# A change to a kernel

A Trainium2 kernel in raw Bass. Each change is traced through the code before it is run; then its result is given, and at the end why.

## The inputs

From the reference program:

~~~python
D_MODEL = 1024
BATCH = 1
SEQ = 256
DEPTH = 2
GRID_W = 64
CTX_LEN = 256
N_MIXERS = 2
N_A_LAYERS = (DEPTH + N_MIXERS - 1) // N_MIXERS
N_B_LAYERS = DEPTH // N_MIXERS
DN_ALPHA = (2.0 * DEPTH) ** 0.25
DN_BETA = (8.0 * DEPTH) ** -0.25
LN_EPS = 1e-5
CHUNK = 128
ROWS_PER_CHUNK = CHUNK // GRID_W
A_WIDTH = D_MODEL
A_HEADS = 8
A_GROUP = A_WIDTH // A_HEADS
GLA_HEADS = 4
GLA_DK = D_MODEL // 2 // GLA_HEADS
GLA_DV = D_MODEL // GLA_HEADS
GLA_QK = GLA_HEADS * GLA_DK
GLA_V = GLA_HEADS * GLA_DV
GLA_GATE_RANK = 16
GLA_TAU = 16.0
GLA_CHUNK = 64
GLA_IN = 2 * GLA_QK + 2 * GLA_V + 2 * GLA_GATE_RANK
PEER_HEADS = 8
PEER_NKEYS = 128
PEER_EXPERTS = PEER_NKEYS * PEER_NKEYS
PEER_QDIM = 128
PEER_HALF = PEER_QDIM // 2
PEER_TOPK = 16
PEER_BLOCK = 128
HEAD_DIM = 64
MIX_WIDTH = D_MODEL
SB_WIDTH = MIX_WIDTH // 2
SB_HEADS = SB_WIDTH // HEAD_DIM
SSM_WIDTH = MIX_WIDTH - SB_WIDTH
SSM_GROUP = 16
SSM_GROUPS = SSM_WIDTH // SSM_GROUP
SSM_STATE = 64
DSA_KV_HEADS = 4
def setup_inputs(seed=0):
    out = dict(first_inputs(seed))
    for name, value in second_inputs(seed + 1).items():
        if name != "x":
            out[name + "_2"] = value
    return out
def setup_inputs(seed=0):
    import zlib
    import numpy as np
    out = dict(_drawn_inputs(seed))
    spreads = {}
    factors = {'ctx': 3.944,
     'c_ctx': 4.432,
     'b_mod': 3.514,
     'a_norm_g': 32.374,
     'a_norm_b': 35.355,
     'a_b_s': 31.085,
     'b_w_gate': 3.197,
     'b_gate_bias': 8.0,
     'b_gn_g': 54.287,
     'ssm_log_dt_2': 47.056,
     'ssm_lam_re_2': 64.0,
     'ssm_lam_im_2': 54.936,
     'ssm_b_re_2': 64.0,
     'ssm_b_im_2': 52.264,
     'ssm_c_re_2': 64.0,
     'ssm_c_im_2': 64.0,
     'ssm_b_glu_2': 49.284}
    for name, (base, spread) in spreads.items():
        noise = np.random.default_rng([zlib.crc32(name.encode()), seed]).standard_normal(out[name].shape)
        drawn = base * np.exp(spread * noise) if base else spread * noise
        out[name] = __import__('jax').numpy.asarray(drawn.astype(out[name].dtype))
    for name, factor in factors.items():
        out[name] = (out[name] * factor).astype(out[name].dtype)
    return out
~~~

## The kernel

This version passes the check below. Parts that the changes do not touch are left out, as marked.

~~~python
from contextlib import ExitStack
import concourse.bass as bass
from concourse import mybir
F32 = mybir.dt.float32
I32 = mybir.dt.int32
U32 = mybir.dt.uint32
ALU = mybir.AluOpType
ACT = mybir.ActivationFunctionType
AX = mybir.AxisListType.X
EPS = 1e-5
ALPHA = 4.0 ** 0.25
# ... lines 12 to 17 stand in the diff
    def free(self, *tokens):
        for sem, value in tokens:
            if self.seen.get(sem, 0) < value:
                self.eng.wait_ge(sem, value)
                self.seen[sem] = value
        return self.eng
    def at(self, *tokens):
        return self.free(*tokens, (self.sem, self.n))
# ... lines 26 to 31 stand in the diff
class Ring:
    def __init__(self, views, sems):
        self.views, self.sems = views, sems
        self.n = len(views)
        self.turn = 0
        self.count = [0] * self.n
        self.readers = [()] * self.n
    def take(self):
        s = self.turn
        self.turn = (s + 1) % self.n
        assert self.readers[s] is not None
        r, self.readers[s] = self.readers[s], None
        return s, self.views[s], r
    def loaded(self, s, ins):
        ins.then_inc(self.sems[s], 16)
        self.count[s] += 16
        return (self.sems[s], self.count[s])
    def release(self, s, *tokens):
        self.readers[s] = tokens
def program(nc, A, out, parts=("mod0", "mix0", "peer0", "mod1", "mix1", "peer1", "sb", "mlp0", "dsa", "mlp1")):
    ctx = ExitStack()
    def sb(name, shape, dt=F32):
        return ctx.enter_context(nc.sbuf_tensor(name, shape, dt))
    def sem(name):
        return ctx.enter_context(nc.semaphore(name))
    PE = Engine(nc.tensor, sem("s_pe"))
    V = Engine(nc.vector, sem("s_v"))
# ... lines 59 to 64 stand in the diff
    BIG = sb("BIG", [128, 16384])
    WRt = sb("WR", [128, 5, 2048])
# ... lines 67 to 73 stand in the diff
    WR = Ring([WRt[:, i, :] for i in range(5)], [sem(f"s_w{i}") for i in range(5)])
    BC = Ring([BCt[:, i, :] for i in range(5)], [sem(f"s_b{i}") for i in range(5)])
    GR = Ring([GRt[:, i, :] for i in range(NG)], [sem(f"s_g{i}") for i in range(NG)])
    ident = sb("ident", [128, 128])
    ones = sb("ones", [128, 128])
    iota16 = sb("iota16", [128, 16])
    kbd = sb("kbd", [128, 256])
    stat = sb("stat", [128, 4, 12])
    mv = sb("mv", [128, 4, 2])
    sd = sb("sd", [128, 4])
    rs = sb("rs", [128, 4])
    tmp = sb("tmp", [128, 512])
    scT = sb("scT", [128, 8, 2])
    scS = sb("scS", [128, 8, 2])
    mrow = sb("mrow", [2, 2, 512])
# ... lines 89 to 103 stand in the diff
    modd = nc.dram_tensor("modd", (2, 2, 6144), F32, kind="Internal").ap()
    def load_once(dst, src, *tokens):
        s = sem(f"s_one{one_loads[0]}")
        one_loads[0] += 1
        D.free(*tokens).dma_start(dst, src).then_inc(s, 16)
        return (s, 16)
    def everyone():
        return (PE.last(), V.last(), S.last(), G.last())
    def barrier():
        t = everyone()
        for e in (PE, V, S, G):
            e.free(*t)
        return t
# ... lines 117 to 122 stand in the diff
        _, a, b = src.shape
        view = view[0:p, 0:a * b].rearrange("p (a b) -> p a b", a=a)
        t = WR.loaded(s, D.free(*readers).dma_start(view, src))
        return s, view, t
    def load_slab(w, n0, n, p=128, kts=8):
        wv = w.rearrange("(k p) n -> p k n", p=p)
        return [load_w(wv[:, k:k + 4, n0:n0 + n], p) for k in range(0, kts, 4)]
    def group(dst, pairs, *tokens):
        e = PE.free(*tokens)
        last = len(pairs) - 1
        for j, (lhs, rhs, *tk) in enumerate(pairs):
            PE.free(*tk)
            mm = e.matmul(dst, lhs, rhs, start=(j == 0), stop=(j == last))
        return PE.done(mm)
    def release_w(slots, t):
        for s, _, _ in slots:
            WR.release(s, t)
# ... lines 140 to 146 left out
    def cols_proj(slab, cols, rhs, n, evac, *tokens):
        for name, c0, m in cols:
            s, ps, readers = PS.take()
            t = group(ps[0:m, 0:n], [(slab[k // 4][1][:, k % 4, c0:c0 + m], rhs(k), slab[k // 4][2])
                                     for k in range(4 * len(slab))], *readers, *tokens)
            PS.release(s, evac(name, ps[0:m, 0:n], t))
        release_w(slab, t)
    flip = [0]
    def copy_out(dst, src, t, *tokens):
        flip[0] ^= 1
        if flip[0]:
            return S.done(S.free(t, *tokens).activation(dst, src, ACT.Copy))
        return V.done(V.free(t, *tokens).tensor_copy(dst, src))
    def to_HT(src, blks, *tokens):
        done = []
        for b in blks:
            for g in range(2):
                s, ps, readers = PS.take()
                e = PE.free(*readers, *tokens)
                for j in range(4):
                    k = 4 * g + j
                    mm = e.transpose(ps[:, j * 128:(j + 1) * 128], src[:, b, k * 128:(k + 1) * 128], ident[:, :])
                t = PE.done(mm)
                t = copy_out(HT[:, 4 * g:4 * g + 4, b * 128:(b + 1) * 128],
                             ps.rearrange("p (a b) -> p a b", a=4), t)
                PS.release(s, t)
                done.append(t)
        return done
    def normalize(src, dst, i, n, *tokens):
        w = min(n, 512)
        for j in range(n // w):
            V.done(V.at(*tokens).bn_stats(stat[:, i, 6 * j:6 * j + 6], src[:, j * w:(j + 1) * w]))
        V.done(V.at().bn_aggr(mv[:, i, :], stat[:, i, 0:6 * (n // w)]))
        t = V.done(V.at().tensor_scalar(mv[:, i, 1:2], mv[:, i, 1:2], EPS, None, ALU.add))
        t = S.done(S.at(t).activation(sd[:, i:i + 1], mv[:, i, 1:2], ACT.Sqrt))
        V.done(V.at(t).reciprocal(rs[:, i:i + 1], sd[:, i:i + 1]))
        return V.done(V.at().tensor_scalar(dst, src, mv[:, i, 0:1], rs[:, i:i + 1], ALU.subtract, ALU.mult))
    def layer_norm(pairs, g_row, b_row, *tokens):
        sg, gv, tg = load_bc(g_row)
        sb_, bv, tb = load_bc(b_row)
        for i, (src, dst) in enumerate(pairs):
            normalize(src, dst, i % 4, 1024, *tokens)
            V.done(V.at(tg).tensor_tensor(dst, dst, gv, ALU.mult))
            t = V.done(V.at(tb).tensor_tensor(dst, dst, bv, ALU.add))
        BC.release(sg, t)
        BC.release(sb_, t)
        return t
    def residual(b, n0, ps, t, gate=None):
        xs = X[:, b, n0:n0 + 512]
        if gate is None:
            return V.done(V.at(t).scalar_tensor_tensor(xs, xs, ALPHA, ps, ALU.mult, ALU.add))
        view, tg = gate
        t = V.done(V.at(t, tg).tensor_tensor(tmp[:, :], ps, view[:, n0:n0 + 512], ALU.mult))
        return V.done(V.at(t).scalar_tensor_tensor(xs, xs, ALPHA, tmp[:, :], ALU.mult, ALU.add)), t
    streams = {0: 0, 1: 0, 2: 1, 3: 1}
# ... lines 202 to 214 stand in the diff
            BC.release(s1, t)
            BC.release(s2, t)
        return t
    t_x = []
    xv = A["x"][0].rearrange("(b p) d -> p b d", p=128)
    cv = A["ctx"][0].rearrange("(b p) d -> p b d", p=128)
    t_x.append(load_once(X[:, 0:2, :], xv))
    t_x.append(load_once(X[:, 2:4, :], cv))
    t_sc = load_once(scT[:, :, :], A["cT"])
    G.done(G.at().memset(ones[:, :], 1.0))
    t_ones = G.last()
    G.done(G.at().affine_select(out=ident[:, :], in_=ones[:, :], compare_op=ALU.is_equal, fill=0.0, base=0,
                                pattern=[[-1, 128]], channel_multiplier=1))
    G.done(G.at().iota(iota16[:, :], pattern=[[1, 16]], base=0, channel_multiplier=0,
# ... lines 229 to 252 stand in the diff
        t_h = to_HT(H, blks, t)
        U = BIG[:, 0:4096].rearrange("p (b n) -> p b n", b=4)
        Vv = BIG[:, 4096:8192].rearrange("p (b n) -> p b n", b=4)
        bs = small[:, 0:8]
        t_bs = load_once(bs, A["a_b_sT"])
        t_w = []
        for n in (2, 3, 0, 1):
            slab = load_slab(A["a_w_in"][0], n * 512, 512)
            dst = (U, Vv)[n // 2]
            def evac(b, ps, t):
                return S.done(S.free(t).activation(dst[:, b, (n % 2) * 512:(n % 2) * 512 + 512], ps,
# ... lines 264 to 270 stand in the diff
                s, ps, readers = PS.take()
                e = PE.free(t_v, wst, *readers)
                for j in range(4):
                    h = 4 * hh + j
                    mm = e.matmul(ps[:, j * 128:(j + 1) * 128], wsv[:, h, :], Vv[:, b, h * 128:(h + 1) * 128],
                                  start=True, stop=True)
                t = PE.done(mm)
                for j in range(4):
                    h = 4 * hh + j
                    us = U[:, b, h * 128:(h + 1) * 128]
                    t2 = V.done(V.at(t, t_bs).scalar_tensor_tensor(us, ps[:, j * 128:(j + 1) * 128], bs[:, h:h + 1],
                                                                   us, ALU.add, ALU.mult))
# ... lines 283 to 293 stand in the diff
                _, view, tg = gates[streams[b]]
                return residual(b, n * 512, ps, t, (view, tg))[1]
# ... lines 296 to 434 stand in the diff
        tri = [SC[:, 0:128], SC[:, 128:256]]
        glT = SC[0:17, 256:1280].rearrange("p (j t) -> p j t", j=2)
        q_ = BIG[:, 0:1024].rearrange("p (h t) -> p h t", h=4)
        k_ = BIG[:, 1024:3072].rearrange("p (h t) -> p h t", h=4)
        v_ = BIG[:, 3072:7168].rearrange("p (b n) -> p b n", b=4)
        bT = BIG[:, 7168:11264].rearrange("p (u t) -> p u t", u=8)
        o = 11264
        EB, EN = BIG[:, o:o + 256], BIG[:, o + 256:o + 512]
        KD = BIG[:, o + 512:o + 1024]
        QI, KI = BIG[:, o + 1024:o + 1280], BIG[:, o + 1280:o + 1536]
        QP = BIG[:, o + 1536:o + 2048].rearrange("p (a b t) -> p a b t", a=2, b=2)
# ... lines 446 to 448 left out
        wgt = BIG[0:17, o:o + 1024].rearrange("p (j n) -> p j n", j=2)
        r_ = H[:, 0:2, :]
        G.done(G.at().affine_select(out=tri[0], in_=ones[:, :], compare_op=ALU.is_ge, fill=0.0, base=0,
                                    pattern=[[1, 128]], channel_multiplier=-1))
        G.done(G.at().memset(SC[0:64, 64:128], 0.0))
        G.done(G.at().affine_select(out=tri[1], in_=ones[:, :], compare_op=ALU.is_ge, fill=0.0, base=0,
                                    pattern=[[-1, 128]], channel_multiplier=1))
        G.done(G.at().memset(SC[64:128, 128:192], 0.0))
        G.done(G.at().memset(SC[0:32, 256:1280], 1.0))
        G.done(G.at().memset(ATT[:, :, :, :], 0.0))
        G.done(G.at().memset(BIG[:, o + 1536:o + 3072], 0.0))
        t_g = G.last()
        t_wg = [load_once(wgt[0:16, :, :], A["b_w_gate"][0].rearrange("j r d -> r j d")),
                load_once(wgt[16:17, :, :], A["b_gate_bias"])]
        t = modulated(1, 0, 1, range(4))
        t_h = to_HT(H, range(4), t)
        barrier()
        w = A["b_w_in"][0]
        def to(dst):
            return lambda name, ps, t: copy_out(dst(name), ps, t)
        slab = load_slab(w, 0, 512)
        cols_proj(slab, [(h, h * 128, 128) for h in range(4)], lambda k: HT[:, k, 0:256], 256,
                  to(lambda h: q_[:, h, :]), *t_h)
        slab = load_slab(w, 512, 512)
        cols_proj(slab, [(h, h * 128, 128) for h in range(4)], lambda k: HT[:, k, :], 512,
                  to(lambda h: k_[:, h, :]), *t_h)
        wv = w.rearrange("(k p) n -> p k n", p=128)
        slab = [load_w(wv[:, k:k + 4, 3072:3104]) for k in (0, 4)]
        cols_proj(slab, [(j, j * 16, 16) for j in range(2)], lambda k: HT[:, k, :], 512,
                  lambda j, ps, t: S.done(S.free(t, t_g).activation(glT[0:16, j, :], ps, ACT.Copy)), *t_h)
        t_gl = S.last()
        for n in range(2):
            slab = load_slab(w, 1024 + n * 512, 512)
# ... lines 482 to 489 left out
        for b in range(4):
            gt = H[:, 2 + b % 2, :]
            for j in range(2):
# ... lines 493 to 503 left out
                for h in range(4):
                    mm = e.matmul(ps[:, h * 128:(h + 1) * 128], gs[:, h * 128:(h + 1) * 128], tri[j],
# ... lines 506 to 511 left out
        barrier()
        Y = H[:, 2:4, :]
        s_turn = 0
        s_read = {}
        for h in range(4):
            so, po, readers = PO.take()
            PE.free(*readers)
            first = [True, True]
            for j in range(2):
                bt = bT[:, 4 * j + h, :]
                b3 = bt.rearrange("p (c t) -> p c t", t=64)
                end = 63 if j == 0 else 0
# ... lines 524 to 537 left out
                for a in range(2):
                    t_q = V.done(V.at().tensor_copy(QP[:, a, :, a * 64:a * 64 + 64], q3[:, :, a * 64:a * 64 + 64]))
                s, ps, readers = PS.take()
                e = PE.free(t_kd, *readers)
                for b in range(4):
                    mm = e.transpose(ps[:, b * 128:(b + 1) * 128], KD[:, b * 128:(b + 1) * 128], ident[:, :])
# ... lines 544 to 550 left out
                for b in range(2):
                    mm = e.matmul(ps[:, b * 128:(b + 1) * 128], KI[:, b * 128:(b + 1) * 128],
# ... lines 553 to 559 left out
                def acc(b, lhs, rhs, last=False):
                    mm = e.matmul(po[:, b, 0:256], lhs, rhs, start=first[b], stop=last)
# ... lines 562 to 570 left out
                for n, (b, a) in enumerate(order):
# ... lines 572 to 580 left out
                    nt = (s_turn + 1) % 4
# ... lines 582 to 585 left out
                    else:
                        c = 2 * b + a
                        t_st = V.done(V.at(t, t_dc, *w_).scalar_tensor_tensor(new, st, dc[:, c:c + 1], ps[:, 0:256],
                                                                              ALU.mult, ALU.add))
                    PS.release(s, t_st)
                    st, s_turn = new, nt
# ... lines 592 to 600 left out
        t_h = to_HT(Y, range(2), t, PE.last())
        mixer_out(A["b_w_out"][0], 1, range(2), t_h)
    def sb_ssm():
        barrier()
        t_h = to_HT(X, range(2))
# ... lines 606 to 611 left out
        uT = H[:, 1, :].rearrange("p (c t) -> p c t", c=4)
# ... lines 613 to 616 left out
        G.done(G.at().affine_select(out=strict, in_=ones[:, :], compare_op=ALU.is_gt, fill=0.0, base=0,
                                    pattern=[[-1, 128]], channel_multiplier=1))
# ... lines 619 to 623 left out
        slab = load_slab(w, 0, 512)
        cols_proj(slab, [(h, h * 64, 64) for h in range(8)], hT, 256, lambda h, ps, t: copy_out(q_[:, h, :], ps, t), *t_h)
        slab = load_slab(w, 512, 512)
        cols_proj(slab, [(h, h * 64, 64) for h in range(8)], hT, 256, lambda h, ps, t: copy_out(k_[:, h, :], ps, t), *t_h)
        slab = load_slab(w, 1024, 512)
        rows_proj(slab, lambda k, b: HT[:, k, b * 128:(b + 1) * 128], range(2), 512,
                  lambda b, ps, t: copy_out(v_[:, b, :], ps, t), *t_h)
        slab = load_slab(w, 1536, 512)
        cols_proj(slab, [(c, c * 128, 128) for c in range(4)], hT, 256, lambda c, ps, t: copy_out(uT[:, c, :], ps, t), *t_h)
        t_p = (V.last(), S.last())
        for h in range(8):
            s, ps, readers = PS.take()
            e = PE.free(*t_p, *readers)
            for sbk in range(2):
                mm = e.matmul(ps[:, sbk * 256:(sbk + 1) * 256], k_[:, h, sbk * 128:(sbk + 1) * 128], q_[:, h, :],
# ... lines 639 to 644 left out
        S.done(S.at().activation(nn, nn, ACT.Exp, scale=-1.0))
# ... lines 646 to 650 left out
        for h in range(8):
            s, ps, readers = PS.take()
            PE.free(t_n, *readers)
            nh = NN[:, h, :]
            group(ps[:, 0:256], [(strict, nh[:, 0:256]), (ones[:, :], nh[:, 256:512])])
            t = group(ps[:, 256:512], [(strict, nh[:, 256:512])])
            t = V.done(V.free(t).tensor_tensor(LL[:, h, :], LL[:, h, :], ps, ALU.add))
            PS.release(s, t)
        t = S.done(S.at(t).activation(ll, ll, ACT.Exp))
        t_w = V.done(V.at(t).tensor_tensor(LL, LL, m8, ALU.mult))
        AO = q_
        for h in range(8):
            s, ps, readers = PS.take()
            PE.free(t_w, *readers)
            t = group(ps[0:64, 0:256], [(v_[:, b, h * 64:(h + 1) * 64], LL[:, h, b * 256:(b + 1) * 256])
                                        for b in range(2)])
            PS.release(s, S.done(S.free(t).activation(AO[:, h, :], ps[0:64, 0:256], ACT.Copy)))
        barrier()
        c_ = sb("s5c", [128, 14, 16])
        cl = [c_[:, i, :] for i in range(14)]
        t_l = [load_once(cl[0], A["ldt"], *everyone()), load_once(cl[1], A["lre"]), load_once(cl[2], A["lim"])]
        dT = sb("s5d", [128, 4])
        bglu = sb("bglu", [128, 4])
        t_d = load_once(dT[:, :], A["s5dT"])
        t_bg = load_once(bglu[:, :], A["bgluT"])
        def vt(o, a, b, op):
            return V.done(V.at().tensor_tensor(o, a, b, op))
        def vs(o, a, s1, s2, o1, o2=None):
            if o2 is None:
                return V.done(V.at().tensor_scalar(o, a, s1, None, o1))
            return V.done(V.at().tensor_scalar(o, a, s1, s2, o1, o2))
        dt, lr, li, ar, ai, cr, ci, den, x0, x1, x2, x3 = cl[0:12]
        t = S.done(S.at(*t_l).activation(dt, dt, ACT.Exp))
        V.free(t)
        t = vt(x0, lr, dt, ALU.mult)
        t = S.done(S.at(t).activation(x0, x0, ACT.Exp))
        V.free(t)
        vt(x1, li, dt, ALU.mult)
        vs(x2, x1, 1.0 / TWO_PI, 12582912.0, ALU.mult, ALU.add)
        vs(x2, x2, -12582912.0, None, ALU.add)
# ... lines 691 to 717 left out
        t1 = BIG[:, 8192:8448]
        t2 = BIG[:, 8448:8704]
# ... lines 720 to 734 left out
        PW = BIG[:, 8704:9216].rearrange("p (i t j) -> p i t j", i=2, t=16)
        V.done(V.at().tensor_copy(PW[:, 0, 0, :], ar))
        V.done(V.at().tensor_copy(PW[:, 1, 0, :], ai))
        for n in range(1, 16):
            pr, pi = PW[:, 0, n - 1, :], PW[:, 1, n - 1, :]
# ... lines 740 to 779 left out
        slab = load_slab(A["ssm_w_glu_2"][0], 0, 512, kts=4)
        def evac(c, ps, t):
            return S.done(S.free(t, t_bg).activation(zT[:, c, :], ps, ACT.Sigmoid, bias=bglu[:, c:c + 1]))
# ... lines 783 to 796 left out
    def mlp(l):
        barrier()
        t_h = to_HT(X, range(2))
        F = BIG[:, 0:8192].rearrange("p (f t) -> p f t", f=32)
# ... lines 801 to 803 left out
            def evac(f, ps, t):
                sr, rl, rr = RL.take()
                t = S.done(S.free(t, *rr).activation(rl, ps, ACT.Relu))
                t2 = V.done(V.free(t).tensor_tensor(F[:, f, :], rl, rl, ALU.mult))
                RL.release(sr, t2)
                return t
# ... lines 810 to 832 left out
    def dsa():
        barrier()
        t_h = to_HT(X, range(2))
# ... lines 836 to 842 left out
        work = BIG[:, 8704:9216]
# ... lines 844 to 861 left out
        slab = [load_w(wv[:, k:k + 4, 1536:1832]) for k in (0, 4)]
# ... lines 863 to 870 left out
        for b in range(2):
            sc = score[:, b * 256:(b + 1) * 256]
# ... lines 873 to 883 left out
        slab = load_slab(w, 1024, 512)
# ... lines 885 to 899 left out
        for b in range(2):
            sc = score[:, b * 256:(b + 1) * 256]
# ... lines 902 to 909 left out
        for h in range(16):
# ... lines 911 to 923 left out
            for b in range(2):
                t = S.done(S.at(t).activation(lg3[:, b, :], lg3[:, b, :], ACT.Exp, bias=c[:, b:b + 1],
                                              accum_out=z[:, b:b + 1]))
# ... lines 927 to 930 left out
            for b in range(2):
                for sk in range(2):
                    mm = e.transpose(ps[:, sk * 256 + b * 128:sk * 256 + b * 128 + 128],
# ... lines 934 to 941 left out
            t = group(ps[0:64, 0:256], [(v_[:, sk, kv * 64:(kv + 1) * 64], pt[:, sk * 256:(sk + 1) * 256])
                                        for sk in range(2)], t, *readers)
            PT.release(sp_, t)
            PS.release(s, S.done(S.free(t).activation(OT[:, h, :], ps[0:64, 0:256], ACT.Copy)))
        t_o = S.last()
        wo = A["dsa_w_out_2"][0]
        for n in range(2):
            slab = load_slab(wo, n * 512, 512, p=64, kts=16)
            rows_proj(slab, lambda k, b: OT[:, k, b * 128:(b + 1) * 128], range(2), 512,
                      lambda b, ps, t: residual(b, n * 512, ps, t), t_o)
        layer_norm([(X[:, b, :], X[:, b, :]) for b in range(2)], A["ln_mix_g_2"][1], A["ln_mix_b_2"][1])
    V.free(*t_x)
    PE.free(*t_x)
    t_silu = ()
    if "mod0" in parts or "mod1" in parts:
# ... lines 957 to 969 stand in the diff
        peer(1, [0, 1])
    if "sb" in parts:
        sb_ssm()
    if "mlp0" in parts:
        mlp(0)
    if "dsa" in parts:
        dsa()
    if "mlp1" in parts:
        mlp(1)
    s_out = sem("s_out")
    D.free(V.last()).dma_start(out[0].rearrange("(b p) d -> p b d", p=128), X[:, 0:2, :]).then_inc(s_out, 16)
    nc.sync.wait_ge(s_out, 16)
    for i in range(2):
        if ms_count[i]:
            nc.sync.wait_ge(s_ms[i], ms_count[i])
# ... lines 985 to 1035 left out
~~~

## The check

Each version is built for the chip and then run in the instruction-level simulator with its race detector on. The run must end, and the outputs must be finite and agree with the reference within bounds. A version can fail by a data race, a semaphore race, a deadlock, NaN or inf, wrong values, a read of memory that it has not written, or a refusal by the build. The simulator fills memory that was never written with NaN and refuses most reads of bytes that still belong to an earlier tile.

## Change 1, to the kernel above

~~~diff
--- before.py
+++ after.py
@@ -12,6 +12,7 @@
 NEG = -3.0e38
 TWO_PI = 6.283185307179586
 PI = 3.141592653589793
+MARKS = []
 class Engine:
     def __init__(self, eng, sem):
         self.eng, self.sem, self.n, self.seen = eng, sem, 0, {}
@@ -26,6 +27,7 @@
     def done(self, ins):
         ins.then_inc(self.sem, 1)
         self.n += 1
+        self.ins = ins
         return (self.sem, self.n)
     def last(self):
         return (self.sem, self.n)
@@ -59,6 +61,8 @@
     S = Engine(nc.scalar, sem("s_act"))
     G = Engine(nc.gpsimd, sem("s_pool"))
     D = Engine(nc.sync, sem("s_sp"))
+    def mark(label):
+        MARKS.append((label, [(n, e.ins.ins.name) for n, e in (("pe", PE), ("v", V), ("s", S)) if e.n]))
     X = sb("X", [128, 4, 1024])
     H = sb("H", [128, 4, 1024])
     HT = sb("HT", [128, 8, 512])
@@ -67,7 +71,7 @@
     BCt = sb("BC", [128, 5, 1024])
     NG = 12
     GRt = BIG[:, 0:NG * 1024].rearrange("p (s n) -> p s n", s=NG)
-    QT = BIG[:, NG * 1024:16384].rearrange("p (h t) -> p h t", h=8)
+    QT = BIG[:, NG * 1024:16384].rearrange("p (b h t) -> p b h t", b=4, h=8)
     PSt = ctx.enter_context(nc.psum_tensor("PS", [128, 8, 512], F32))
     PS = Ring([PSt[:, i, :] for i in range(4)], [None] * 4)
     PO = Ring([PSt[:, 4 + 2 * i:6 + 2 * i, :] for i in range(2)], [None] * 2)
@@ -89,15 +93,23 @@
     MR = Ring([mrow[:, i, :] for i in range(2)], [sem(f"s_m{i}") for i in range(2)])
     s_ms = [sem(f"s_ms{i}") for i in range(2)]
     ms_count = [0, 0]
+    BRt = sb("BR", [128, 1024])
+    BR = Ring([BRt[32 * i:32 * i + 1, :] for i in range(4)], [sem(f"s_r{i}") for i in range(4)])
     one_loads = [0]
     DG = Ring([sb(f"dg{i}", [128, 128]) for i in range(3)], [None] * 3)
-    V16 = sb("V16", [128, 16, 16])
-    I16 = sb("I16", [128, 16, 16], U32)
-    T16 = sb("T16", [128, 8, 16])
-    P16 = sb("P16", [128, 8, 16], U32)
-    IDX = sb("IDX", [128, 2, 128], I32)
-    WT = sb("WT", [128, 2, 128])
-    ACTV = sb("ACTV", [128, 2, 128])
+    V16 = sb("V16", [128, 2, 16])
+    I16 = sb("I16", [128, 2, 16], U32)
+    I16f = sb("I16f", [128, 2, 16])
+    T16 = sb("T16", [128, 16])
+    P16 = sb("P16", [128, 16], U32)
+    AB = sb("AB", [128, 2, 16], U32)
+    ABf = sb("ABf", [128, 2, 16])
+    SCU = sb("SCU", [128, 2, 256])
+    OH = sb("OH", [128, 2, 16, 16])
+    sums = sb("sums", [128, 2])
+    IDX = sb("IDX", [128, 4, 16], I32)
+    WT = sb("WT", [128, 4, 16])
+    ACTV = sb("ACTV", [128, 4, 16])
     small = sb("small", [128, 8])
     SC = sb("SC", [128, 2048])
     cand = sb("cand", [128, 256])
@@ -117,6 +129,18 @@
     def load_bc(row, *tokens):
         s, view, readers = BC.take()
         t = BC.loaded(s, D.free(*readers, *tokens).dma_start(view, row.partition_broadcast(128)))
+        return s, view, t
+    def spread_bc(row, *tokens):
+        r, line, readers = BR.take()
+        t_r = BR.loaded(r, D.free(*readers, *tokens).dma_start(line, row.unsqueeze(0)))
+        s, view, readers = BC.take()
+        for n in range(2):
+            p, ps, pr = PS.take()
+            t = PE.done(PE.free(t_r, *pr).matmul(ps, ones[32 * r:32 * r + 1, :], line[:, n * 512:(n + 1) * 512],
+                                                 start=True, stop=True))
+            t = S.done(S.free(t, *readers).activation(view[:, n * 512:(n + 1) * 512], ps, ACT.Copy))
+            PS.release(p, t)
+        BR.release(r, PE.last())
         return s, view, t
     def load_w(src, p=128):
         s, view, readers = WR.take()
@@ -202,13 +226,13 @@
     mod_done = {}
     def mod_row(l, j, st):
         return modd[l, st, j * 1024:(j + 1) * 1024]
-    def modulated(l, j_shift, j_scale, blks):
-        for st in (0, 1):
+    def modulated(l, j_shift, j_scale, blks, load=load_bc):
+        for st in (1, 0):
             own = [b for b in blks if streams[b] == st]
             if not own:
                 continue
-            s1, sc_v, t1 = load_bc(mod_row(l, j_scale, st), *mod_done[l])
-            s2, sh_v, t2 = load_bc(mod_row(l, j_shift, st), *mod_done[l])
+            s1, sc_v, t1 = load(mod_row(l, j_scale, st), *mod_done[l, j_scale])
+            s2, sh_v, t2 = load(mod_row(l, j_shift, st), *mod_done[l, j_shift])
             for b in own:
                 V.done(V.at(t1).scalar_tensor_tensor(H[:, b, :], sc_v, 1.0, X[:, b, :], ALU.add, ALU.mult))
                 t = V.done(V.at(t2).tensor_tensor(H[:, b, :], H[:, b, :], sh_v, ALU.add))
@@ -229,24 +253,30 @@
                        allow_small_or_imprecise_dtypes=True))
     t_const = G.done(G.at().memset(kbd[:, :], 0.0))
     barrier()
-    def modulation(l):
+    def modulation(l, first, slabs):
         w = A["w_mod"][l]
-        last = []
-        for n in range(12):
+        for n in range(first, first + slabs):
             slab = load_slab(w, n * 512, 512)
             m, row, readers = MR.take()
             t_b = MR.loaded(m, D.free(*readers).dma_start(
                 row, A["b_mod"][l, n * 512:(n + 1) * 512].partition_broadcast(2)))
             s, ps, readers = PS.take()
-            t = group(ps[0:2, :], [(scS[:, k, :], slab[k // 4][1][:, k % 4, :], slab[k // 4][2])
-                                   for k in range(8)], *readers, *t_silu)
+            e = PE.free(*readers, *t_silu)
+            for k in range(8):
+                PE.free(slab[k // 4][2])
+                mm = e.matmul(ps[0:2, :], scS[:, k, :], slab[k // 4][1][:, k % 4, :], start=(k == 0), stop=(k == 7))
+                if k == 3:
+                    yield
+            t = PE.done(mm)
             release_w(slab, t)
             t = V.done(V.at(t, t_b).tensor_tensor(row, row, ps[0:2, :], ALU.add))
             PS.release(s, t)
             S.free(t).dma_start(modd[l, :, n * 512:(n + 1) * 512], row).then_inc(s_ms[m], 16)
             ms_count[m] += 16
             MR.release(m, (s_ms[m], ms_count[m]))
-        mod_done[l] = [(s_ms[0], ms_count[0]), (s_ms[1], ms_count[1])]
+            yield
+        for j in range(first // 2, (first + slabs) // 2):
+            mod_done[l, j] = ((s_ms[0], ms_count[0]), (s_ms[1], ms_count[1]))
     def chunk_mlp():
         blks = range(4)
         t = modulated(0, 0, 1, blks)
@@ -264,7 +294,11 @@
                                                    ACT.Gelu_apprx_tanh))
             rows_proj(slab, lambda k, b: HT[:, k, b * 128:(b + 1) * 128], blks, 512, evac, *t_h)
         t_u = S.last()
+        mark("proj uv")
         t_v = layer_norm([(Vv[:, b, :], Vv[:, b, :]) for b in blks], A["a_norm_g"][0], A["a_norm_b"][0], t_u)
+        for _ in modulation(0, 4, 8):
+            pass
+        mark("mod b")
         ws, wsv, wst = load_w(A["a_w_sT"])
         for b in blks:
             for hh in range(2):
@@ -283,11 +317,13 @@
                 PS.release(s, t2)
         WR.release(ws, t)
         t_h = to_HT(U, blks, V.last(), PE.last())
+        mark("uT")
         mixer_out(A["a_w_out"][0], 0, blks, t_h)
+        mark("mix out")
     def mixer_out(w, l, blks, t_h):
         gates = {}
         for st in sorted({streams[b] for b in blks}):
-            gates[st] = load_bc(mod_row(l, 2, st), *mod_done[l])
+            gates[st] = load_bc(mod_row(l, 2, st), *mod_done[l, 2])
         for n in range(2):
             slab = load_slab(w, n * 512, 512)
             def evac(b, ps, t):
@@ -296,139 +332,185 @@
             rows_proj(slab, lambda k, b: HT[:, k, b * 128:(b + 1) * 128], blks, 512, evac, *t_h)
         for s, _, _ in gates.values():
             BC.release(s, V.last())
-        layer_norm([(X[:, b, :], X[:, b, :]) for b in blks], A["ln_g"][l, 0], A["ln_b"][l, 0])
-    def peer(l, blks):
-        barrier()
-        t_k = [load_once(kbd[0:64, 0:128], A["keysT"][l, 0], *everyone()),
+    def peer(l, order, more=()):
+        wq = [load_slab(A["p_w_q"][l], n * 512, 512) for n in range(2)]
+        ready = {}
+        t_q = {}
+        units = [(b, h) for b in order for h in range(8)]
+        used = [()] * 4
+        def prepare(b):
+            for r, op in ((A["ln_g"][l, 0], ALU.mult), (A["ln_b"][l, 0], ALU.add)):
+                s, view, t = spread_bc(r)
+                if op == ALU.mult:
+                    normalize(X[:, b, :], X[:, b, :], 0, 1024)
+                    yield
+                BC.release(s, V.done(V.at(t).tensor_tensor(X[:, b, :], X[:, b, :], view, op)))
+                yield
+            t = modulated(l, 3, 4, [b], spread_bc)
+            yield
+            t_h = to_HT(H, [b], t)
+            yield
+            qrow = SC[:, 0:1024]
+            t_sc = V.last()
+            for n in range(2):
+                s, ps, readers = PS.take()
+                t = group(ps, [(HT[:, k, b * 128:(b + 1) * 128], wq[n][k // 4][1][:, k % 4, :], wq[n][k // 4][2])
+                               for k in range(8)], *readers, *t_h)
+                t = S.done(S.free(t, t_sc).activation(qrow[:, n * 512:(n + 1) * 512], ps, ACT.Copy))
+                PS.release(s, t)
+                yield
+                s, ps, readers = PS.take()
+                e = PE.free(t, *readers)
+                for j in range(4):
+                    h = 4 * n + j
+                    mm = e.transpose(ps[:, j * 128:(j + 1) * 128], qrow[:, h * 128:(h + 1) * 128], ident[:, :])
+                t = PE.done(mm)
+                t = S.done(S.free(t).activation(QT[:, b, 4 * n:4 * n + 4, :], ps.rearrange("p (h t) -> p h t", h=4),
+                                                ACT.Copy))
+                PS.release(s, t)
+                yield
+            t_q[b] = t
+        def route(u):
+            b, h = units[u]
+            i = u % 4
+            sc = SCU[:, u % 2, :]
+            s, ps, readers = PS.take()
+            t = PE.done(PE.free(*t_k, t_q[b], *readers).matmul(ps[:, 0:256], QT[:, b, h, :], kbd[:, :],
+                                                               start=True, stop=True))
+            t = S.done(S.free(t, V.last()).activation(sc, ps[:, 0:256], ACT.Copy))
+            PS.release(s, t)
+            yield
+            V.free(t)
+            for r in range(2):
+                scr = sc[:, r * 128:(r + 1) * 128]
+                V.done(V.at().max(V16[:, r, 0:8], scr))
+                V.done(V.at().max_index(I16[:, r, 0:8], V16[:, r, 0:8], scr))
+                V.done(V.at().match_replace(scr, V16[:, r, 0:8], scr, NEG))
+                yield
+                V.done(V.at().max(V16[:, r, 8:16], scr))
+                V.done(V.at().max_index(I16[:, r, 8:16], V16[:, r, 8:16], scr))
+                yield
+            V.done(V.at().tensor_copy(I16f[:, :, :], I16[:, :, :]))
+            c3 = cand[:, :].rearrange("p (a b) -> p a b", a=16)
+            V.done(V.at().tensor_tensor(c3, V16[:, 0, :].unsqueeze(2).to_broadcast([128, 16, 16]),
+                                        V16[:, 1, :].unsqueeze(1).to_broadcast([128, 16, 16]), ALU.add))
+            V.done(V.at().max(T16[:, 0:8], cand[:, :]))
+            yield
+            V.done(V.at().max_index(P16[:, 0:8], T16[:, 0:8], cand[:, :]))
+            V.done(V.at().match_replace(cand[:, :], T16[:, 0:8], cand[:, :], NEG))
+            yield
+            V.done(V.at().max(T16[:, 8:16], cand[:, :]))
+            V.done(V.at().max_index(P16[:, 8:16], T16[:, 8:16], cand[:, :]))
+            yield
+            V.done(V.at().tensor_scalar(AB[:, 0, :], P16[:, :], 4, None, ALU.logical_shift_right))
+            V.done(V.at().tensor_scalar(AB[:, 1, :], P16[:, :], 15, None, ALU.bitwise_and))
+            V.done(V.at().tensor_copy(ABf[:, :, :], AB[:, :, :]))
+            yield
+            V.done(V.at().tensor_tensor(OH[:, :, :, :], ABf[:, :, :].unsqueeze(3).to_broadcast([128, 2, 16, 16]),
+                                        iota16[:, :].unsqueeze(1).unsqueeze(1).to_broadcast([128, 2, 16, 16]),
+                                        ALU.is_equal))
+            V.done(V.at().tensor_tensor(OH[:, :, :, :], OH[:, :, :, :],
+                                        I16f[:, :, :].unsqueeze(2).to_broadcast([128, 2, 16, 16]), ALU.mult))
+            yield
+            V.done(V.at().tensor_reduce(ABf[:, :, :], OH[:, :, :, :], AX, ALU.add))
+            V.done(V.at().tensor_scalar(ABf[:, 0, :], ABf[:, 0, :], 128.0, float(l * 16384), ALU.mult, ALU.add))
+            t_idx = V.done(V.at(*used[i]).tensor_tensor(IDX[:, i, :], ABf[:, 0, :], ABf[:, 1, :], ALU.add))
+            w = WT[:, i, :]
+            t = V.done(V.at().tensor_scalar(w, T16[:, :], T16[:, 0:1], None, ALU.subtract))
+            t = S.done(S.at(t).activation(w, w, ACT.Exp, accum_out=sums[:, 0:1]))
+            ready[u] = t_idx
+            yield
+            V.done(V.at(t).reciprocal(sums[:, 1:2], sums[:, 0:1]))
+            V.done(V.at().tensor_scalar(w, w, sums[:, 1:2], None, ALU.mult))
+        def gather(table, u, j):
+            s, view, readers = GR.take()
+            e = G.free(*readers, ready[u])
+            t = GR.loaded(s, e.indirect_dma_start(view, None, table, bass.IndirectOffsetOnAxis(
+                ap=IDX[:, u % 4, j:j + 1], axis=0)))
+            return s, view, t
+        def prepare_rest():
+            for b in order[1:]:
+                yield from prepare(b)
+            for slab in wq:
+                release_w(slab, PE.last())
+        def finish(b, po, t):
+            sg, view, tgate = spread_bc(mod_row(l, 5, streams[b]), *mod_done[l, 5])
+            for half in range(2):
+                _, tp = residual(b, half * 512, po[1][:, half, :], t, (view, tgate))
+            BC.release(sg, tp)
+            PO.release(po[0], tp)
+            yield
+            normalize(X[:, b, :], X[:, b, :], 0, 1024)
+            yield
+            for r, op in ((A["ln_g"][l, 1], ALU.mult), (A["ln_b"][l, 1], ALU.add)):
+                s, view, t = spread_bc(r)
+                BC.release(s, V.done(V.at(t).tensor_tensor(X[:, b, :], X[:, b, :], view, op)))
+                yield
+        def others():
+            for work in more:
+                yield from work
+        mark("peer start")
+        for _ in prepare(order[0]):
+            pass
+        t_k = [load_once(kbd[0:64, 0:128], A["keysT"][l, 0], PE.last()),
                load_once(kbd[64:128, 128:256], A["keysT"][l, 1])]
-        t = modulated(l, 3, 4, blks)
-        t_h = to_HT(H, blks, t)
-        nt = 128 * len(blks)
-        for n in range(2):
-            slab = load_slab(A["p_w_q"][l], n * 512, 512)
-            def evac(h, ps, t):
-                return copy_out(QT[:, h, 0:nt], ps, t)
-            cols_proj(slab, [(4 * n + j, j * 128, 128) for j in range(4)], lambda k: HT[:, k, 0:nt], nt, evac, *t_h)
-        t_q = (V.last(), S.last())
-        barrier()
-        ready = {}
-        IV = I16[:, :, :]
-        used = {0: (), 1: ()}
-        def route(b):
-            i = b % 2
-            t_s = []
-            for q in range(4):
-                s, ps, readers = PS.take()
-                e = PE.free(*t_k, *t_q, *readers)
-                for j in range(2):
-                    mm = e.matmul(ps[:, j * 256:(j + 1) * 256], QT[:, 2 * q + j, b * 128:(b + 1) * 128], kbd[:, :],
-                                  start=True, stop=True)
-                t = PE.done(mm)
-                t = S.done(S.free(t, V.last()).activation(SC[:, q * 512:(q + 1) * 512], ps, ACT.Copy))
-                PS.release(s, t)
-                t_s.append(t)
-            yield
-            for r in range(16):
-                sc = SC[:, r * 128:(r + 1) * 128]
-                V.done(V.at(t_s[r // 4]).max(V16[:, r, 0:8], sc))
-                V.done(V.at().max_index(I16[:, r, 0:8], V16[:, r, 0:8], sc))
-                yield
-                V.done(V.at().match_replace(sc, V16[:, r, 0:8], sc, NEG))
-                V.done(V.at().max(V16[:, r, 8:16], sc))
-                yield
-                V.done(V.at().max_index(I16[:, r, 8:16], V16[:, r, 8:16], sc))
-            yield
-            c3 = cand[:, :].rearrange("p (a b) -> p a b", a=16)
-            for h in range(8):
-                V.done(V.at().tensor_tensor(c3, V16[:, 2 * h, :].unsqueeze(2).to_broadcast([128, 16, 16]),
-                                            V16[:, 2 * h + 1, :].unsqueeze(1).to_broadcast([128, 16, 16]), ALU.add))
-                V.done(V.at().max(T16[:, h, 0:8], cand[:, :]))
-                yield
-                V.done(V.at().max_index(P16[:, h, 0:8], T16[:, h, 0:8], cand[:, :]))
-                V.done(V.at().match_replace(cand[:, :], T16[:, h, 0:8], cand[:, :], NEG))
-                yield
-                V.done(V.at().max(T16[:, h, 8:16], cand[:, :]))
-                V.done(V.at().max_index(P16[:, h, 8:16], T16[:, h, 8:16], cand[:, :]))
-                yield
-            If = cand[:, :].rearrange("p (h q a) -> p h q a", h=8, q=2)
-            V.done(V.at().tensor_copy(cand[:, :], I16[:, :, :].rearrange("p r a -> p (r a)")))
-            pos = P16[:, :, :].rearrange("p h k -> p (h k)")
-            half = V16[:, 0:8, :].rearrange("p h k -> p (h k)")
-            other = V16[:, 8:16, :].rearrange("p h k -> p (h k)")
-            halfu = half.bitcast(U32)
-            picked = I16[:, 0:8, :].rearrange("p h k -> p (h k)").bitcast(F32)
-            oh4 = SC[:, :].rearrange("p (h k a) -> p h k a", h=8, k=16)
-            for q, (op, arg) in enumerate(((ALU.logical_shift_right, 4), (ALU.bitwise_and, 15))):
-                V.done(V.at().tensor_scalar(halfu, pos, arg, None, op))
-                V.done(V.at().tensor_copy(other, halfu))
-                yield
-                V.done(V.at().tensor_tensor(oh4, V16[:, 8:16, :].unsqueeze(3).to_broadcast([128, 8, 16, 16]),
-                                            iota16[:, :].unsqueeze(1).unsqueeze(1).to_broadcast([128, 8, 16, 16]),
-                                            ALU.is_equal))
-                yield
-                V.done(V.at().tensor_tensor(oh4, oh4, If[:, :, q, :].unsqueeze(2).to_broadcast([128, 8, 16, 16]),
-                                            ALU.mult))
-                yield
-                dst = (picked, other)[q]
-                V.done(V.at().tensor_reduce(dst, SC[:, :].rearrange("p (k a) -> p k a", a=16), AX, ALU.add))
-                yield
-            V.done(V.at().tensor_scalar(picked, picked, 128.0, float(l * 16384), ALU.mult, ALU.add))
-            V.done(V.at(*used[i]).tensor_tensor(IDX[:, i, :], picked, other, ALU.add))
-            t_idx = V.last()
-            w3 = WT[:, i, :].rearrange("p (h k) -> p h k", h=8)
-            t = V.done(V.at().tensor_tensor(w3, T16[:, :, :], T16[:, :, 0:1].to_broadcast([128, 8, 16]), ALU.subtract))
-            t = S.done(S.at(t).activation(WT[:, i, :], WT[:, i, :], ACT.Exp))
-            V.done(V.at(t).tensor_reduce(small[:, 0:8], w3, AX, ALU.add))
-            V.done(V.at().reciprocal(small[:, 0:8], small[:, 0:8]))
-            V.done(V.at().tensor_tensor(w3, w3, small[:, 0:8].unsqueeze(2).to_broadcast([128, 8, 16]), ALU.mult))
-            ready[b] = (t_idx, V.last())
-        def gather(table, b, j):
-            s, view, readers = GR.take()
-            e = G.free(*readers, ready[b][0])
-            t = GR.loaded(s, e.indirect_dma_start(view, None, table, bass.IndirectOffsetOnAxis(
-                ap=IDX[:, b % 2, j:j + 1], axis=0)))
-            return s, view, t
-        sg, gv, tg = load_bc(A["ln_g"][l, 1])
-        sb_, bv, tb = load_bc(A["ln_b"][l, 1])
-        gates = {st: load_bc(mod_row(l, 5, st), *mod_done[l]) for st in sorted({streams[b] for b in blks})}
-        for _ in route(blks[0]):
+        mark("prep0")
+        for _ in route(0):
             pass
-        for b in blks:
-            i = b % 2
-            nxt = route(b + 1) if b + 1 in blks else iter(())
-            av = ACTV[:, i, :]
-            for j in range(128):
-                s, view, t = gather(A["p_u"], b, j)
-                t = V.done(V.free(t).tensor_tensor_reduce(view, view, H[:, b, :], 1.0, 0.0, ALU.mult, ALU.add,
-                                                          av[:, j:j + 1]))
-                GR.release(s, t)
-            t = S.done(S.at(V.last()).activation(av, av, ACT.Gelu_apprx_tanh))
-            t_a = V.done(V.at(t, ready[b][1]).tensor_tensor(av, av, WT[:, i, :], ALU.mult))
-            so, po, readers = PO.take()
-            PE.free(*readers)
-            for j in range(128):
-                s, view, t = gather(A["p_v"], b, j)
-                sdg, dg, dr = DG.take()
-                td = S.done(S.free(t_a, *dr).activation(dg[:, :], ident[:, :], ACT.Copy, scale=av[:, j:j + 1]))
-                for half in range(2):
-                    mm = PE.free(t, td).matmul(po[:, half, :], dg[:, :], view[:, half * 512:(half + 1) * 512],
-                                               start=(j == 0), stop=(j == 127))
-                t = PE.done(mm)
-                GR.release(s, t)
-                DG.release(sdg, t)
+        mark("route0")
+        G.free(*everyone())
+        rest, extra, ends = prepare_rest(), others(), iter(())
+        for u in range(len(units) + 1):
+            if u == 6:
+                for _ in rest:
+                    pass
+            nxt = route(u + 1) if u + 1 < len(units) else iter(())
+            if u % 8 == 1:
+                mark(f"unit {u}")
+            if u:
+                b, h = units[u - 1]
+                if h == 0:
+                    po = PO.take()
+                    PE.free(*po[2])
+                av = ACTV[:, (u - 1) % 4, :]
+                t = S.done(S.at(V.last()).activation(av, av, ACT.Gelu_apprx_tanh))
+                t_a = V.done(V.at(t).tensor_tensor(av, av, WT[:, (u - 1) % 4, :], ALU.mult))
+            for j in range(16):
+                if u < len(units):
+                    s, view, t = gather(A["p_u"], u, j)
+                    t = V.done(V.free(t).tensor_tensor_reduce(view, view, H[:, units[u][0], :], 1.0, 0.0, ALU.mult,
+                                                              ALU.add, ACTV[:, u % 4, j:j + 1]))
+                    GR.release(s, t)
+                if u:
+                    s, view, t = gather(A["p_v"], u - 1, j)
+                    t_last = t
+                    sdg, dg, dr = DG.take()
+                    td = S.done(S.free(t_a, *dr).activation(dg[:, :], ident[:, :], ACT.Copy, scale=av[:, j:j + 1]))
+                    for half in range(2):
+                        mm = PE.free(t, td).matmul(po[1][:, half, :], dg[:, :], view[:, half * 512:(half + 1) * 512],
+                                                   start=(h == 0 and j == 0), stop=(h == 7 and j == 15))
+                    t = PE.done(mm)
+                    GR.release(s, t)
+                    DG.release(sdg, t)
                 next(nxt, None)
-            used[i] = ((GR.sems[s], GR.count[s]),) + tuple((GR.sems[k], GR.count[k]) for k in range(NG))
+                for back in (ends, rest):
+                    if next(back, 0) != 0:
+                        break
+                else:
+                    next(extra, None)
             for _ in nxt:
                 pass
-            _, view, tgate = gates[streams[b]]
-            for half in range(2):
-                _, tp = residual(b, half * 512, po[:, half, :], t, (view, tgate))
-            PO.release(so, tp)
-            normalize(X[:, b, :], X[:, b, :], 0, 1024)
-            V.done(V.at(tg).tensor_tensor(X[:, b, :], X[:, b, :], gv, ALU.mult))
-            V.done(V.at(tb).tensor_tensor(X[:, b, :], X[:, b, :], bv, ALU.add))
-        for s in [sg, sb_] + [g[0] for g in gates.values()]:
-            BC.release(s, V.last())
+            if u:
+                used[(u - 1) % 4] = (t_last,)
+                if h == 7:
+                    for _ in ends:
+                        pass
+                    ends = finish(b, po, t)
+        for _ in ends:
+            pass
+        for _ in extra:
+            pass
+        mark("peer end")
         barrier()
     def gla():
         barrier()
@@ -957,13 +1039,16 @@
         t = S.done(S.at(t_sc).activation(scS[:, :, :], scT[:, :, :], ACT.Sigmoid))
         t_silu = (V.done(V.at(t).tensor_tensor(scS[:, :, :], scS[:, :, :], scT[:, :, :], ALU.mult)),)
     if "mod0" in parts:
-        modulation(0)
+        for _ in modulation(0, 0, 4):
+            pass
     if "mix0" in parts:
         chunk_mlp()
     if "peer0" in parts:
-        peer(0, [0, 1, 2, 3])
-    if "mod1" in parts:
-        modulation(1)
+        peer(0, [2, 3, 0, 1], (modulation(1, 0, 4), modulation(1, 4, 8)) if "mod1" in parts else ())
+    elif "mod1" in parts:
+        for g in (modulation(1, 0, 4), modulation(1, 4, 8)):
+            for _ in g:
+                pass
     if "mix1" in parts:
         gla()
     if "peer1" in parts:
~~~

### Trace

1. Hunks in order.
 - `MARKS`, `self.ins`, `mark`: host-side labels, no instruction.
 - `QT` becomes `(b h t)`, b=4, h=8, over BIG 12288:16384.
 - New `BR`: four one-partition lines at 0/32/64/96, with semaphores `s_r0..3`. Routing buffers shrink to one head each; `SCU`, `OH`, `I16f`, `AB`, `ABf`, `sums` are new; IDX/WT/ACTV get 4 slots of 16.
 - `spread_bc`: row DMA, two K=1 matmuls, two ScalarE copies into a BC slot.
 - `modulated`: streams in order (1, 0), per-j `mod_done`, selectable loader.
 - `modulation`: a generator over a slab range, yielding inside the matmul group.
 - `chunk_mlp`: runs `modulation(0, 4, 8)`. `mixer_out`: loses its layer norm.
 - `peer`: rewritten around (block, head) units, without the opening `barrier()`.
 - Main: `modulation(0, 0, 4)`, with layer 1's modulation passed in as `more`.

2. Space, in bytes per partition.
 - X, H, HT 49152; BIG 65536 (114688); WR 40960 (155648); BC 20480 (176128). ident through mrow add 8640 (184768), BR 4096 (188864), DG 1536 (190400).
 - V16/I16/I16f 384, T16/P16 128, AB/ABf 256, SCU and OH 4096, sums 8, IDX/WT/ACTV 768: 196040. small, SC, cand bring 205288; s5c/s5d/bglu 206216.
 - The page on SBUF in the Trainium skill gives about 208 KiB usable, so about 6600 remain. Growth is 9736 − 6144 = 3592. Allocations in left-out lines cannot be counted; the printed sum fits.

3. `QT`: 4·8·128 = 4096 columns, exactly 12288:16384, and GR takes 0:12288. They do not overlap.

4. `spread_bc` operands: `ones[32 * r:32 * r + 1, :]` and `line` start on the same partition 32r, a legal row-tile start. The output is [128, 512] fp32, one bank.
 - Could two row tiles write one bank at once, which the Trainium skill's PSUM page warns of? Each half takes its own PS slot and waits `*pr`, the prior evacuation.
 - The BC view is written after `*readers`; the line is freed with `PE.last()`, after both matmuls.
 - V waits on the second copy's S count, which requires the first increment too.

5. `mod_done` keys. `modulation(0,0,4)` sets j 0,1; `modulation(0,4,8)` sets 2..5 before `mixer_out` reads `[0, 2]` and peer reads 3, 4, 5. Layer 1 sets 0..5 before peer 0 ends, through `for _ in extra`. Each later DMA on `s_ms[m]` follows a row reload that waits for the earlier count, so increments do not mix.

6. `modulation` holds a PS slot and two WR slots across its k==3 yield. Could a ring wrap onto a held slot and trip the `assert`?
 - `wq` holds 4 of 5 WR slots until `prepare_rest` ends. `next(back, 0) != 0` breaks on None, so `extra` runs only after ends and rest are exhausted.
 - One `prepare` yields 3+1+1+4 = 9 times; three blocks give 27. u=0 takes 16, u=1 takes 11 at j=0..10. At j=11 rest ends and releases wq, and extra makes call 1.
 - Calls 1–5 fall in u=1, 6–21 in u=2, 22–25 in u=3. Odd calls leave PS held: after 5 and after 21. Until the next call only the route's single PS take occurs, so slot s+1 is taken, not s.
 - `finish`, with six takes, first runs at u=9, long after. The 24 yields are over by u=3, so the rings never meet a held slot.

7. Accumulation across the yield: the modulation group has its own bank; po has banks 4–7. `start=(h == 0 and j == 0)` touches only its own bank, and the bits of the held bank are not cleared by others.

8. Removed opening barrier. Who still touches H, HT, SC, QT and the BIG slots?
 - V rewrites X and H after residuals that waited on the last PE work, which postdates old H reads.
 - HT copies wait on transposes issued after the mixer's matmuls, and PE completes in order.
 - `qrow` and QT writes wait on PE tokens that follow V's H writes, so gla's SC and BIG users on V and PE are behind them.
 - GR overwrites U/Vv only after `G.free(*everyone())`.
 - kbd reload waits `PE.last()`, after peer 0's score matmuls; PE had passed the initial barrier after G's memset.

9. `route` for u=0: scores go to SCU[0]; `max`, `max_index`, `match_replace` per half, each under `V.at()`. cand index = a·16+b, so shift 4 selects half 0 and `& 15` half 1; the one-hot picks I16f over [128,2,16,16]. IDX = a·128 + b + l·16384. The arithmetic matches the removed code. It yields 11 times, within 16 j steps, and `for _ in nxt` drains it.
 - Is every block prepared in time? `route(8)` starts at u=7 and u==6 forces rest.

10. IDX reuse: `used[(u - 1) % 4] = (t_last,)` names only the last p_v gather, where the old code named all slots. Can V overwrite IDX under an earlier one?
 - Unit w's p_v gathers run at iteration w+1; slot w%4 is rewritten by `route(w+4)` at iteration w+3.
 - Iteration w+2 issues 32 gathers over 12 slots. G first waits PE tokens on each reused p_v slot, and those PE matmuls waited on their gathers. V waits on p_u gathers issued after that. All 16 reads are ordered.

11. ACTV slot u%4: S reads unit u−4 at iteration u−3; V at iteration u first waits this iteration's gelu on S, later in S's stream. `sums` and WT pass between V and S on tokens both ways. H in the dot products uses `V.free(t)` without self-wait, but the `V.at()` ops of the route come between.

12. `finish`: t is the last PE token, passed as an argument, as is `po`, so rebinding does no harm. `residual` returns the multiply's token, releasing po and the gate. Slot 0 of PO is released during u=9, taken again at u=17. Block 1 ends at u=32, and ends is drained after the loop.

13. Layer norm moved: peer 0 covers all four blocks, peer 1 blocks 0 and 1, the ones its mixers changed. Values are preserved.

14. Deadlock: every wait names an instruction emitted earlier, so emission order is a valid schedule.

15. Weighing: no fault found. The riskiest new access is IDX rewritten on one token, closed by `e = G.free(*readers, ready[u])`. The left-out allocations and `e.ins.ins.name` leave some doubt. The forecast is a pass.

Verdict before the run: it passes the check (chance of passing: 80 in 100).

### Result

The version failed with a data race.

~~~text
RaceCondition: Single-core race (core 0)
WRITE(BIG) without proper synchronization with prior op WRITE(BIG) that updates s_g11 to 1056, but this WRITE only waited on s_g11 >= 1040. Both are SDMA packets (numbered per (queue, engine) ring, over the whole run, in the order their producers registered them): prior is packets on SWDGE queue 0 (qPoolDynamic) engines 0,1,2,3,4,5,6,7,8,9,10,11,12,13,14,15 (#791 on engine 0); current is packets on HWDGE queue of SP (qSPDynamicHW) engines 0,1,2,3,4,5,6,7,8,9,10,11,12,13,14,15 (#131 on engine 0): different DMA queues, and nothing but a waited semaphore orders packets across queues. Remedy: wait [cut]
Prior Instruction I-10010 :  PL DMACopy out=[dt.float32@BIG_set+11264:[[16384, 128], [1, 1024]]] in=[dt.float32@in_p_v_dram_set:[[1024, 32768], [1, 1024]], dt.int32@IDX_set+3:[[64, 128], [1, 1]], R[Pool_last_index_10008]] queue=qPoolDynamic mode=Copy oob_is_err=True cce_op=AluOpType.bypass single_packet=False ant_dge_precooked=False  update:S[s_g11]+=16
Current Instruction I-12418 :  SP DMACopy out=[dt.float32@BIG_set+11264:[[16384, 16], [512, 2], [1, 512]]] in=[dt.float32@in_b_w_gate_dram_set:[[512, 16], [8192, 2], [1, 512]]] queue=qSPDynamicHW mode=Copy oob_is_err=True cce_op=AluOpType.bypass single_packet=False ant_dge_precooked=True  update:S[s_one6]+=16
~~~

## Trying a fix

The message sets the SP load `load_once(wgt[0:16, :, :], ...)` in `gla` against a Pool gather into GR slot 11, BIG 11264:12288. Its 1056 is the gather's count, #791: `p_v`, j=3, u=25. SP's waits reached only 1040. The load has no tokens, and `barrier()` leaves out SP. Formerly `modulation(1)` ran after `peer(0)`, so its slab loads drew SP forward; the change moved it inside, ending by u=3. The last `finish` row DMA then waits for the BR line released at u=25, j=2, just before that gather. The repair must put SP behind PE's `p_v` reads and V's `p_u` accesses: `*everyone()` on the first load, whose waits also cover the second. Of the printed loads, the first into `kbd` and the one into `cl[0]` already carry tokens.

~~~diff
--- before.py
+++ after.py
@@ -541,5 +541,5 @@
         G.done(G.at().memset(BIG[:, o + 1536:o + 3072], 0.0))
         t_g = G.last()
-        t_wg = [load_once(wgt[0:16, :, :], A["b_w_gate"][0].rearrange("j r d -> r j d")),
+        t_wg = [load_once(wgt[0:16, :, :], A["b_w_gate"][0].rearrange("j r d -> r j d"), *everyone()),
                 load_once(wgt[16:17, :, :], A["b_gate_bias"])]
         t = modulated(1, 0, 1, range(4))
~~~

PE's last token follows every `p_v` matmul and V's every `p_u` dot product, each of which waited for its gather, so slot 11 is finished before SP writes. All tokens name earlier instructions, so no cycle arises, and no memory is added. Later loads in `gla` stand behind the same waits in SP order. What remains is a second race or wrong values that this stop hid, likely in left-out lines or peer 1. A pass is favoured. Chance of passing: 82 in 100.

The patched version passed the check.

The pass confirms that the race came from the load without tokens, and shows no second fault behind it; the patched version was not run on a chip. The patch cures the fault. PE's and V's tokens would do: G's in `*everyone()` adds order, and holds the load behind G's memsets in `gla`, an overlap given up. `D.free(*barrier())` in place of `peer`'s closing `barrier()` is another mend. Neither of these two forms was run.

## Why change 1 failed

The Trainium skill's page on DMA decides it: DMAs on different queues are not ordered by themselves, and SP had to wait for something that shows the gather complete. `barrier()` names `for e in (PE, V, S, G)`, so SP knows only what its own waits reached. Before the change, the WR slots that layer 1's modulation reused after `peer` made SP wait for later PE tokens. A chip could be harmed: gate weights and gathered rows could overwrite each other.

The trace in hindsight. No step visited `t_wg = [load_once(wgt[0:16, :, :], ...` in `gla()`. Step 8 asked who still touches BIG when `peer` starts, but not what `D` writes into BIG after `peer` ends, nor what the closing `barrier()` covers.

Step 6 found that layer 1's modulation now ends by u=3, yet drew no conclusion about the waits that its 24 `load_w` calls had given `D` and that moved with it. The column sum was printed: o = 11264 = 11·1024, the first column of the last GR slot.

Step 14 covers deadlock only, and step 15's "no fault found" was false. The patched version's pass bears out the IDX order of step 10 in the simulator.

To carry over. When work is moved from between two phases, list the waits its loads gave the issuing queue, and check each token-free DMA of the next phase against them, since a barrier that omits that queue orders nothing there.
